# A change to a kernel

A Trainium2 kernel in Tile. Each change is traced through the code before it is run; then its result is given, and at the end why.

## The inputs

From the reference program:

~~~python
D_MODEL = 1024
BATCH = 1
SEQ = 512
DEPTH = 1
HEAD_DIM = 64
SWA_HEADS = 8
SWA_KV_HEADS = 2
SWA_GROUP = SWA_HEADS // SWA_KV_HEADS
WINDOW = 128
DIFF_HEADS = 4
DIFF_VDIM = 2 * HEAD_DIM
BLOCK = 128
D_FF = 2816
CONV_WIDTH = 3
RMS_EPS = 1e-6
NEG_INF = -1e30
SWA_Q = SWA_HEADS * HEAD_DIM
SWA_KV = SWA_KV_HEADS * HEAD_DIM
DIFF_QK = DIFF_HEADS * 2 * HEAD_DIM
DIFF_V = DIFF_HEADS * DIFF_VDIM
IN_COLS = SWA_Q + 2 * SWA_KV + 2 * DIFF_QK + DIFF_V + 2 * D_MODEL
kernel_name = "hybrid_swa_sink_diffattn_alibi_convffn_adaln"
_drawn_inputs = setup_inputs
def setup_inputs(seed: int = 0) -> dict:
    key = jax.random.key(seed)
    ks = jax.random.split(key, 20)
    nrm = lambda k, shape, s: jax.random.normal(k, shape, jnp.float32) * s
    D = D_MODEL
    return {
        "x": nrm(ks[0], (BATCH, SEQ, D), 1.0),
        "c": nrm(ks[1], (BATCH, D), 1.0),
        "w_ada": nrm(ks[2], (DEPTH, D, 6 * D), 0.5 * D ** -0.5),
        "b_ada": nrm(ks[3], (DEPTH, 6 * D), 0.02),
        "norm1_g": 1.0 + nrm(ks[4], (DEPTH, D), 0.02),
        "w_in": nrm(ks[5], (DEPTH, D, IN_COLS), D ** -0.5),
        "swa_sinks": nrm(ks[6], (DEPTH, SWA_HEADS), 1.0),
        "diff_lambda": nrm(ks[7], (DEPTH, 4, HEAD_DIM), 0.1),
        "diff_subln_g": 1.0 + nrm(ks[8], (DEPTH, DIFF_VDIM), 0.02),
        "w_branch_swa": nrm(ks[9], (DEPTH, SWA_Q, D), SWA_Q ** -0.5),
        "w_branch_diff": nrm(ks[10], (DEPTH, DIFF_V, D), DIFF_V ** -0.5),
        "w_out": nrm(ks[11], (DEPTH, D, D), D ** -0.5),
        "norm2_g": 1.0 + nrm(ks[12], (DEPTH, D), 0.02),
        "w_up": nrm(ks[13], (DEPTH, D, 2 * D_FF), D ** -0.5),
        "conv_w": nrm(ks[14], (DEPTH, CONV_WIDTH, D_FF), CONV_WIDTH ** -0.5),
        "conv_b": nrm(ks[15], (DEPTH, D_FF), 0.02),
        "w_down": nrm(ks[16], (DEPTH, D_FF, D), D_FF ** -0.5),
        "final_g": 1.0 + nrm(ks[17], (D,), 0.02),
    }
def setup_inputs(seed=0):
    import zlib
    import numpy as np
    out = dict(_drawn_inputs(seed))
    spreads = {}
    factors = {'norm1_g': 8.0,
     'swa_sinks': 100.505,
     'diff_lambda': 3.973,
     'diff_subln_g': 27.309,
     'norm2_g': 8.0,
     'conv_b': 22.233,
     'final_g': 24.826}
    for name, (base, spread) in spreads.items():
        noise = np.random.default_rng([zlib.crc32(name.encode()), seed]).standard_normal(out[name].shape)
        drawn = base * np.exp(spread * noise) if base else spread * noise
        out[name] = __import__('jax').numpy.asarray(drawn.astype(out[name].dtype))
    for name, factor in factors.items():
        out[name] = (out[name] * factor).astype(out[name].dtype)
    return out
~~~

## The kernel

This version passes the check below. Parts that the changes do not touch are left out, as marked.

~~~python
from contextlib import ExitStack
import concourse.bass as bass
import concourse.tile as tile
from concourse import mybir
from concourse.masks import make_identity
from concourse._compat import with_exitstack
F32 = mybir.dt.float32
F32R = mybir.dt.float32r
AF = mybir.ActivationFunctionType
ALU = mybir.AluOpType
PSUM = bass.MemoryType.PSUM
P = 128
D = 1024
S = 512
KT = D // P
NT = S // P
DFF = 2816
FT = DFF // P
EPS = 1e-6
NEG = -1e30
LAM_INIT = 0.2
SWA_PAIRS = 4
DIFF_HEADS = 4
WB = 3
HP = 100000
ST = 6
ADA_LAG = 1
ADA_EVERY = 8
ADA_EASY = 20
ADA_START = 4
V_LAG = 13
STAT_LAG = 10
NORM_LAG = 16
SWA_FILL = (2, 2, 5, 2, 2, 2, 2, 3)
DIFF_FILL = (3, 2, 4, 2)
WARM = 14
GROUPS = ((0,), (1,), (2,), (3,), (4,), (5,), (6,), (7,))
AC_CUT = 7
MOD_AT = 2
COL_KA = 512
COL_VA = 640
COL_QD = 768
COL_KD = 1280
COL_VD = 1792
COL_GA = 2304
COL_GD = 3328
# ... lines 47 to 69 left out
):
# ... lines 71 to 73 left out
    def pool(name, bufs=1, space=None, stack=ctx):
        kw = {} if space is None else {"space": space}
        return stack.enter_context(tc.tile_pool(name=name, bufs=bufs, reuse_waits="tile", **kw))
    cpool = pool("const")
    big = pool("big")
    wp = pool("w")
    ps = pool("ps", space=PSUM)
    def bank(tag, bufs, shape, name, dt=F32):
        return ps.tile(shape, dt, tag=tag, bufs=bufs, name=name)
    def fbank(name):
        return bank("f", 2, [P, S], name)
    def sbank(name, shape=(P, S)):
        return bank("s", 3, list(shape), name)
    def tbank(name, shape=(P, S)):
        return bank("t", 2, list(shape), name)
    def vbank(name):
        return bank("v", 1, [P, S], name)
    def raw_tile(shape, name):
        return wp.tile(shape, F32, tag="raw", bufs=4, name=name)
    def split_pair(raw, shape, name):
        hi = wp.tile(shape, F32R, tag="whi", bufs=WB, name=name + "_h")
        lo = wp.tile(shape, F32R, tag="wlo", bufs=WB, name=name + "_l")
        split(hi, lo, raw)
        return hi, lo
    def split(hi, lo, src):
        nc.scalar.copy(hi, src)
        nc.vector.tensor_sub(lo, src, hi.bitcast(F32))
    def mm3(o, lh, ll, rh, rl, start, stop):
        nc.tensor.matmul(o, lh, rh, start=start, stop=False)
        nc.tensor.matmul(o, lh, rl, start=False, stop=False)
        nc.tensor.matmul(o, ll, rh, start=False, stop=stop)
    def mm3_rows(groups):
        for a, b, start, stop in ((0, 0, True, False), (0, 1, False, False), (1, 0, False, True)):
            for o, lhs, rhs in groups:
                nc.tensor.matmul(o, lhs[a], rhs[b], start=start, stop=stop)
    ident = cpool.tile([P, P], F32, name="ident")
    make_identity(nc, ident)
    ones = cpool.tile([P, P], F32, name="ones")
    nc.gpsimd.memset(ones, 1.0)
    warm = cpool.tile([P, 1], F32, name="warm")
    nc.vector.memset(warm, 0.0)
    nc.scalar.activation(warm, warm, AF.Exp)
    mhalf = cpool.tile([P, 4], F32, name="mhalf")
    nc.gpsimd.memset(mhalf, -0.5)
    qsc = cpool.tile([P, 4], F32, name="qsc")
# ... lines 119 to 121 left out
    dsw = cpool.tile([P, 256], F32, name="dsw")
# ... lines 123 to 125 left out
    ddf = cpool.tile([P, 512], F32, name="ddf")
    nc.gpsimd.iota(ddf, [[1, 512]], base=-384, channel_multiplier=-1, allow_small_or_imprecise_dtypes=True)
    nc.gpsimd.affine_select(ddf, ddf, [[-1, 512]], ALU.is_ge, NEG, base=384, channel_multiplier=1)
    crow8 = cpool.tile([8, P], F32, name="crow8")
    nc.sync.dma_start(crow8, c.rearrange("o (a p) -> (o a) p", p=P))
    NR = 16 + 8 + 1
    rows = cpool.tile([NR, P], F32, name="rows")
# ... lines 133 to 135 left out
    crow = cpool.tile([88, P], F32, name="crow")
    sink = cpool.tile([P, 8], F32, name="sink")
    lamv = cpool.tile([P, 4, 64], F32, name="lamv")
    pc8 = tbank("pc8", (P, 8))
    nc.tensor.transpose(pc8, crow8, ident[:8, :8])
    def rstd_start(ssq, n, d, wpool, plus=None):
        ms = wpool.tile([P, n], F32, tag="rs_a", bufs=3, name="ms")
        if plus is None:
            nc.vector.tensor_scalar(ms, ssq, 1.0 / d, EPS, ALU.mult, ALU.add)
        else:
            nc.vector.scalar_tensor_tensor(ms, ssq, 1.0 / d, plus, ALU.mult, ALU.add)
        r0 = wpool.tile([P, n], F32, tag="rs_c", bufs=3, name="r0")
        nc.gpsimd.tensor_tensor(r0, ms, mhalf[:, :n], ALU.pow)
        return ms, r0
    def rstd_end(dst, ms, r0, n, wpool):
        t = wpool.tile([P, n], F32, tag="rs_b", bufs=3, name="rt")
        if n == 1:
            nc.vector.scalar_tensor_tensor(t, r0, r0, ms, ALU.mult, ALU.mult)
        else:
            nc.vector.tensor_mul(t, r0, r0)
            nc.vector.tensor_mul(t, t, ms)
        nc.vector.scalar_tensor_tensor(dst, t, -3.0, r0, ALU.add, ALU.mult)
    def rstd_m2(dst, ssq, n, d, wpool, plus=None):
        rstd_end(dst, *rstd_start(ssq, n, d, wpool, plus), n, wpool)
    def parts_of(n):
        a = big.tile([P, 6, S], F32R, tag=f"h{n}A", name=f"hT{n}A")
        b = big.tile([P, 2, S], F32R, tag=f"h{n}B", name=f"hT{n}B")
        return [a[:, k] for k in range(6)] + [b[:, k] for k in range(2)]
# ... lines 164 to 166 left out
    xn = pp.tile([P, NT, D], F32, name="xn")
    groups = GROUPS
    adaw, w0 = {}, {}
    def load_ada(g):
        k, m = g[0], len(g)
        aw = pp.tile([P, 2, KT, m * P], F32, tag="adaw", bufs=2, name=f"adaw{k}")
        for j, base in ((0, D), (1, 0)):
            nc.sync.dma_start(
                aw[:, j], wada[:, base + k * P : base + (k + m) * P].rearrange("(a p) n -> p a n", p=P)
            )
        adaw[k] = aw
# ... lines 178 to 180 left out
    for g in groups:
        if g[0]:
            load_ada(g)
        for k in g:
            r = raw_tile([P, 768], f"w0_{k}")
            nc.sync.dma_start(r, win[k * P : (k + 1) * P, 0:768])
            w0[k] = r
# ... lines 188 to 193 left out
    DONE = (0, 4, 2, 5, 1, 3)
# ... lines 195 to 197 left out
    cs = cpool.tile([P, 8], F32, name="cs")
# ... lines 199 to 204 left out
    cols = cpool.tile([P, NR], F32, name="cols")
# ... lines 206 to 211 left out
    def ac_ops(gi, lo, hi):
        g = groups[gi]
        if lo == 0:
            ac[gi] = [pp.tile([P, 2, len(g) * P], F32, tag=f"ac{b}", bufs=2, name=f"ac{gi}_{b}") for b in range(2)]
# ... lines 216 to 224 left out
    def reduce_mod(gi):
        pas = []
        for i, k in enumerate(groups[gi]):
            pa = tbank(f"pa{k}", (P, 2))
            for j in range(2):
                nc.tensor.matmul(
                    pa[:, j : j + 1], ac[gi][0][:, j, i * P : (i + 1) * P], ones[:, 0:1], start=True, stop=True
                )
            pas.append(pa)
        return pas
    def finish_mod(gi, pas):
        for k, pa in zip(groups[gi], pas):
            m = pp.tile([P, 16], F32, tag="mod", bufs=3, name=f"mod{k}")
            nc.vector.scalar_tensor_tensor(
                m[:, 0:1], pa[:, 0:1], bsc1[:, k : k + 1], n1g[:, k : k + 1], ALU.add, ALU.mult
            )
            nc.vector.tensor_add(m[:, 1:2], pa[:, 1:2], bsh[:, k : k + 1])
            mods[k] = m
    def w0_views(k):
        wh, wl = wts[k]
        return [
            a.rearrange(f, **n)
            for a, f, n in (
                (w0[k][:, 0:512], "p (a i d) -> p i a d", dict(a=2, i=4)),
                (wh[:, 0:512], "p (i a d) -> p i a d", dict(i=4, a=2)),
                (wl[:, 0:512], "p (i a d) -> p i a d", dict(i=4, a=2)),
            )
        ]
    def split_hi(k):
        pl, nb = (wp, WB) if k % 2 == 0 else (pp, 2)
        wh = pl.tile([P, 768], F32R, tag="whi", bufs=nb, name=f"w0h{k}")
        wl = pl.tile([P, 768], F32R, tag="wlo", bufs=nb, name=f"w0l{k}")
        wts[k] = (wh, wl)
        rq, wq, lq = w0_views(k)
        nc.scalar.copy(wq, rq)
        nc.scalar.copy(wh[:, 512:768], w0[k][:, 512:768])
    def split_lo(k, part):
        wh, wl = wts[k]
        if part == 0:
            rq, wq, lq = w0_views(k)
            nc.vector.tensor_tensor(lq, rq, wq.bitcast(F32), ALU.subtract)
        else:
            nc.vector.tensor_sub(wl[:, 512:768], w0[k][:, 512:768], wh[:, 512:768].bitcast(F32))
    hfs, pts = {}, {}
    def h_turn(k):
        pts[k] = tbank(f"xt{k}")
        for t in range(NT):
            nc.tensor.transpose(pts[k][:, t * P : (t + 1) * P], xn[:, t, k * P : (k + 1) * P], ident)
    def h_tile(k):
        hf = pp.tile([P, S], F32, tag="hf", bufs=2, name=f"hf{k}")
        for dst in (hTh[k], hf):
            nc.scalar.activation(dst, pts[k], AF.Identity, bias=mods[k][:, 1:2], scale=mods[k][:, 0:1])
        hfs[k] = hf
    def h_low(k):
        nc.vector.tensor_sub(hTl[k], hfs[k], hTh[k].bitcast(F32))
    def mm_k(k, part):
        wh, wl = wts[k]
        last = k == KT - 1
        if last and part == 2:
            return
        for i in DONE:
            for p in (1, 2) if last and part else (part,):
                lhs, rhs = ((wh, hTh), (wl, hTh), (wh, hTl))[p]
                nc.tensor.matmul(
                    acc6[i], lhs[:, i * P : (i + 1) * P], rhs[k], start=k == 0 and p == 0, stop=last and p == 2
                )
    def keep_warm(n):
        for i in range(n):
            nc.tensor.matmul(acc6[5][:, :P], ident, ones, start=True, stop=True)
    keep_warm(WARM)
    ac_ops(0, 0, KT)
    rst = pp.tile([P, NT], F32, name="rst")
    half = [None] * NT
    def stat(t):
        sq = pp.tile([P, D], F32, tag="sq", bufs=1, name=f"sq{t}")
        ss = pp.tile([P, 1], F32, tag="ss", bufs=4, name=f"ss{t}")
        nc.scalar.activation(sq, xn[:, t], AF.Square, accum_out=ss)
        half[t] = rstd_start(ss, 1, D, pp)
    HEAD = 256
    def normalise(t):
        rstd_end(rst[:, t : t + 1], *half[t], 1, pp)
        nc.vector.tensor_scalar_mul(xn[:, t, :HEAD], xn[:, t, :HEAD], rst[:, t : t + 1])
    pts[0] = tbank("xt0")
    def turn(t):
        nc.tensor.transpose(pts[0][:, t * P : (t + 1) * P], xn[:, t, 0:P], ident)
# ... lines 310 to 323 left out
    def scale_x(t):
        nc.scalar.activation(xn[:, t, HEAD:], xn[:, t, HEAD:], AF.Copy, scale=rst[:, t : t + 1])
# ... lines 326 to 359 left out
    at = ExitStack()
    ap = pool("att", stack=at)
    qa = big.tile([P, 4, 2, S], F32R, tag="qa", name="qa")
    ka = big.tile([P, 2, S], F32R, tag="kvA", name="ka")
    va = big.tile([P, 4, P], F32, tag="kvB", name="va")
    outa = [big.tile([P, 4, S], F32R, tag=f"out{g}", name=f"outa{g}") for g in "hl"]
    def evac(hi, lo, src, scale=None):
        if scale is None:
            nc.scalar.copy(hi, src)
            nc.vector.tensor_sub(lo, src, hi.bitcast(F32))
        else:
            nc.scalar.activation(hi, src, AF.Copy, scale=scale)
            nc.vector.scalar_tensor_tensor(lo, src, scale, hi.bitcast(F32), ALU.mult, ALU.subtract)
    def evac_q(i):
        evac(qa[:, i, 0], qa[:, i, 1], acc6[i], qsc[:, i : i + 1])
# ... lines 375 to 377 left out
    vT = ap.tile([P, S], F32, tag="tmp", bufs=2, name="vaT")
    nc.scalar.copy(vT, acc6[5])
    evac_q(1)
    def turn_va():
        pv = tbank("pva")
        for t in range(NT):
            nc.tensor.transpose(pv[:, t * P : (t + 1) * P], vT[:, t * P : (t + 1) * P], ident)
        nc.scalar.copy(va, pv.rearrange("p (t d) -> p t d", t=NT))
    pcv = tbank("pcv", (P, 88))
    nc.tensor.transpose(pcv, crow, ident[:88, :88])
    cv = cpool.tile([P, P], F32, name="cv")
    nc.vector.tensor_copy(cv[:, :88], pcv)
    lp = cpool.tile([P, 2, 64], F32, name="lp")
    ls = cpool.tile([P, 2], F32, name="ls")
    nlam = cpool.tile([P, 1], F32, name="nlam")
# ... lines 393 to 397 left out
    nsink = cpool.tile([P, 8], F32, name="nsink")
    nc.vector.tensor_scalar_mul(nsink, sink, -1.0)
    def load_cols(src, col, name):
        r = raw_tile([P, KT, P], name)
        nc.sync.dma_start(r, src[:, col : col + P].rearrange("(a p) n -> p a n", p=P))
        return split_pair(r, [P, KT, P], name)
    def proj(o, wts, rh, rl, sl=slice(0, S)):
        wh, wl = wts
        for k in range(KT):
            mm3(o[:, sl], wh[:, k], wl[:, k], rh[:, k, sl], rl[:, k, sl], k == 0, k == KT - 1)
# ... lines 408 to 411 left out
    def prefetch():
        while units and len(loaded) < 2:
            load, run = units.pop(0)
            loaded.append((load(), run))
    def fill(n):
        for _ in range(n):
            if not current:
                prefetch()
                if loaded:
                    wts, run = loaded.pop(0)
                    current.append(run(wts))
                    if tick[0]:
                        prefetch()
            if tick[0] == 7:
                prefetch()
            if current:
                try:
                    next(current[0])
                except StopIteration:
                    current.clear()
            for e in list(later):
                e[0] -= 1
                if e[0] <= 0:
                    later.remove(e)
                    e[1]()
            tick[0] += 1
            if tick[0] >= ADA_START and tick[0] % ADA_EVERY == 0:
                next(ada, None)
    def after(n, fn):
        later.append([n, fn])
    def steps(o, wts, rhs, nk, k0=0, cl=slice(0, P)):
        wh, wl = wts
        for k in range(nk):
            mm3(o, wh[:, k, cl], wl[:, k, cl], rhs[0][k0 + k], rhs[1][k0 + k], k == 0, k == nk - 1)
            if k < nk - 1:
                yield
# ... lines 448 to 450 left out
    def swa_scores(i, blocks):
        if 0 in blocks:
            c = pairs[i] = Pair()
            c.mx, c.nm, c.lsum, c.es = (
                ap.tile([P, 2, NT], F32, tag=t, bufs=2, name=f"{t}{i}") for t in ("mx", "nm", "lsum", "es")
            )
            c.sb = [ap.tile([P, 2, P], F32, tag="st0", bufs=2, name=f"st{i}_0")]
            c.sb += [ap.tile([P, 2, 256], F32, tag="st", bufs=ST, name=f"st{i}_{n}") for n in range(1, NT)]
# ... lines 459 to 477 left out
        for n in blocks:
            w = P if n == 0 else 2 * P
            for j in range(2):
                with tc.high_priority(offset=HP):
                    c.last = nc.vector.tensor_tensor_reduce(
                        c.sb[n][:, j, :w], sps[n // 2, j][:, n % 2, :w], dsw[:, 256 - w : 256], 1.0, -3e38, ALU.add, ALU.max,
                        c.mx[:, j, n : n + 1],
                    )
    def swa_softmax(i):
        with tc.high_priority(offset=HP):
            c = pairs[i]
            for j in range(2):
# ... lines 490 to 492 left out
                nc.scalar.activation(c.es[:, j], c.nm[:, j], AF.Exp, bias=sink[:, h : h + 1])
                for n in range(NT):
                    w = P if n == 0 else 2 * P
                    nc.scalar.activation(
                        c.sb[n][:, j, :w], c.sb[n][:, j, :w], AF.Exp, bias=c.nm[:, j, n : n + 1], scale=slope,
                        accum_out=c.lsum[:, j, n : n + 1],
                    )
                nc.vector.tensor_add(c.lsum[:, j], c.lsum[:, j], c.es[:, j])
                nc.vector.reciprocal(c.lsum[:, j], c.lsum[:, j])
                for n in range(NT):
                    w = P if n == 0 else 2 * P
                    nc.vector.tensor_scalar_mul(c.sb[n][:, j, :w], c.sb[n][:, j, :w], c.lsum[:, j, n : n + 1])
    def swa_transpose(i, j):
        c = pairs[i]
        pt = ap.tile([P, 1024], F32, tag="aTh" if j == 0 else "aTl", bufs=2, name=f"pT{i}_{j}")
        for b in range(2):
            wb = 512 if b == 0 else 384
            tp = tbank(f"tp{i}_{j}_{b}")
            for m in range(wb // P):
                kb, n = 2 * b + m // 2, 2 * b + m // 2 + m % 2
                off = (kb - max(0, n - 1)) * P
                nc.tensor.transpose(tp[:, m * P : (m + 1) * P], c.sb[n][:, j, off : off + P], ident)
            with tc.high_priority(offset=HP):
                c.copied = nc.scalar.copy(pt[:, b * 512 : b * 512 + wb], tp[:, :wb])
        c.pT.append(pt)
    def swa_values(i):
        o = vbank(f"oa{i}")
        for kb in (0, 2, 1, 3):
            w = P if kb == 3 else 2 * P
            for j in range(2):
                rows = slice(64 * j, 64 * j + 64)
                nc.tensor.matmul(
                    o[rows, kb * P : kb * P + w], va[:, kb, rows],
                    pairs[i].pT[j][:, kb * 256 : kb * 256 + w],
                    start=kb == 0, stop=kb == 3, tile_position=(0, 64 * j),
                )
        with tc.high_priority(offset=HP):
            evac(outa[0][:, i], outa[1][:, i], o)
    heads = {}
    def add_head(h):
        def q(wts):
            t = heads[h] = ap.tile([P, 6, S], F32R, tag="qkv", bufs=2, name=f"qkv{h}")
            o = fbank(f"pq{h}")
            yield from steps(o, wts, hT, KT)
            evac(t[:, 0], t[:, 1], o, 2.0 ** (2 * h - 1))
        def k(wts):
            t = heads[h]
            o = fbank(f"pk{h}")
            yield from steps(o, wts, hT, KT)
            evac(t[:, 2], t[:, 3], o)
        def v(wts):
            t = heads[h]
            o = fbank(f"pw{h}")
            yield from steps(o, wts, hT, KT)
            vT = ap.tile([P, S], F32, tag="tmp", bufs=2, name=f"vT{h}")
            nc.scalar.copy(vT, o)
            def turn():
                pv = tbank(f"pv{h}")
                for m in range(NT):
                    nc.tensor.transpose(pv[:, m * P : (m + 1) * P], vT[:, m * P : (m + 1) * P], ident)
                evac(t[:, 4], t[:, 5], pv)
            after(V_LAG, turn)
        for run, col in ((q, COL_QD), (k, COL_KD), (v, COL_VD)):
            units.append((lambda col=col: load_cols(win, col + h * P, f"w{col}_{h}"), run))
    AW = 384
    def diff_scores(*ss):
        ops = []
        for s in ss:
            h, n = divmod(s, NT)
            t = heads[h]
            w = (n + 1) * P
            if n == 0:
                firsts[h] = [sbank(f"sd{h}_{m}", (P, 2, 256)) for m in range(2)]
            sps = [
                firsts[h][m][:, n, :w] if n < 2 else (vbank if n + m == 4 else sbank)(f"sd{h}_{n}_{m}")[:, :w]
                for m in range(2)
            ]
            mm3_rows([
                (
                    sps[m],
                    [t[64 * m : 64 * m + 64, b, n * P : (n + 1) * P] for b in range(2)],
                    [t[64 * m : 64 * m + 64, 2 + b, :w] for b in range(2)],
                )
                for m in range(2)
            ])
            ops.append((s, sps, w))
        for s, sps, w in ops:
            h, n = divmod(s, NT)
            mx = ap.tile([P, 2], F32, tag="dmx", bufs=3, name=f"dmx{h}_{n}")
            pm = []
            for m in range(2):
                st = ap.tile([P, w], F32, tag="st", bufs=ST, name=f"sd{h}_{n}_{m}")
                with tc.high_priority(offset=HP):
                    nc.vector.tensor_tensor_reduce(
                        st, sps[m], ddf[:, 512 - w : 512], 1.0, -3e38, ALU.add, ALU.max, mx[:, m : m + 1]
                    )
                pm.append(st)
            scored[s] = mx, pm
    def diff_softmax(s):
        with tc.high_priority(offset=HP):
            h, n = divmod(s, NT)
            slope = 2.0 ** (-2 * (h + 1))
            mx, pm = scored[s]
            lsum = ap.tile([P, 2], F32, tag="dls", bufs=3, name=f"dls{h}_{n}")
            nc.vector.tensor_scalar_mul(mx, mx, -slope)
            for m in range(2):
                nc.scalar.activation(
                    pm[m], pm[m], AF.Exp, bias=mx[:, m : m + 1], scale=slope, accum_out=lsum[:, m : m + 1]
                )
            nc.vector.reciprocal(lsum, lsum)
            nc.vector.tensor_mul(lsum[:, 1:2], lsum[:, 1:2], nlam)
            nc.vector.tensor_scalar_mul(pm[1], pm[1], lsum[:, 1:2])
            nc.vector.scalar_tensor_tensor(pm[0], pm[0], lsum[:, 0:1], pm[1], ALU.mult, ALU.add)
            probs[s] = pm[0]
    def diff_transpose(s):
        h, n = divmod(s, NT)
        if n == 0:
            aTs[h] = [ap.tile([P, 1664], F32R, tag=g, bufs=2, name=f"{g}{h}") for g in ("aTh", "aTl")]
        tp = tbank(f"td{h}_{n}")
        for k in range(n + 1):
            nc.tensor.transpose(tp[:, k * P : (k + 1) * P], probs[s][:, k * P : (k + 1) * P], ident)
        hi, lo = (a.rearrange("p (b q) -> p b q", q=P)[:, n : 4 * n + 1 : 3] for a in aTs[h])
        with tc.high_priority(offset=HP):
            evac(hi, lo, tp[:, : (n + 1) * P].rearrange("p (k q) -> p k q", q=P))
    def diff_values(h):
        t, (aTh, aTl) = heads[h], aTs[h]
        o = vbank(f"od{h}")
        for k in range(NT):
            q0 = k * P
            mm3(
                o[:, q0:], t[:, 4, k * P : (k + 1) * P], t[:, 5, k * P : (k + 1) * P],
                aTh[:, k * AW + q0 : k * AW + 512], aTl[:, k * AW + q0 : k * AW + 512],
                k == 0, k == NT - 1,
            )
        sq = ap.tile([P, S], F32, tag="tmp", bufs=2, name=f"sq{h}")
        of = ap.tile([P, S], F32, tag="of", bufs=2, name=f"of{h}")
        nc.scalar.activation(sq, o, AF.Square)
        nc.scalar.activation(of, o, AF.Copy, scale=sublnc)
        def stats():
            pss = tbank(f"pss{h}", (P, NT))
            for n in range(NT):
                nc.tensor.matmul(pss[:, n : n + 1], sq[:, n * P : (n + 1) * P], ones[:, 0:1], start=True, stop=True)
            rs = ap.tile([P, NT], F32, tag="drs", bufs=2, name=f"drs{h}")
            rstd_m2(rs, pss, NT, P, ap)
            def spread():
                rb = tbank(f"rb{h}")
                for n in range(NT):
                    nc.tensor.transpose(rb[:, n * P : (n + 1) * P], rs[:, n : n + 1].to_broadcast([P, P]), ident)
                nc.vector.tensor_mul(of, of, rb)
                split(outd[0][:, h], outd[1][:, h], of)
            after(NORM_LAG, spread)
        after(STAT_LAG, stats)
    mod_rows = tc.dram_tile([4, D], F32, name="mod_rows")
    def ada_load(idx, hf, k):
        c0 = (2 + idx) * D + hf * S
        r = raw_tile([P, 2, S], f"ra{idx}{hf}_{k}")
        nc.sync.dma_start(r, wada[k * P : (k + 2) * P, c0 : c0 + S].rearrange("(a p) n -> p a n", p=P))
        return r
    def ada_rows():
        todo = [(idx, hf, k) for idx in range(4) for hf in range(2) for k in range(0, KT, 2)]
        r = ada_load(*todo[0])
        yield
        for (idx, hf, k), job in zip(todo, todo[1:] + [None]):
            nxt = ada_load(*job) if job else None
            if k == 0:
                ac = big.tile([P, S], F32, tag=("sq2", "g2b1")[hf], name=f"arow{idx}{hf}")
            with tc.high_priority(offset=HP // 2) if tick[0] > ADA_EASY else ExitStack():
                for a in range(2):
                    cc = cs[:, k + a : k + a + 1]
                    if k + a == 0:
                        nc.vector.tensor_scalar_mul(ac, r[:, a], cc)
                    else:
                        nc.vector.scalar_tensor_tensor(ac, r[:, a], cc, ac, ALU.mult, ALU.add)
            if k == KT - 2:
                after(ADA_LAG, lambda idx=idx, hf=hf, ac=ac: ada_spread(idx, hf, ac))
            r = nxt
            yield
    def ada_spread(idx, hf, ac):
        pr = tbank(f"pr{idx}{hf}", (P, P))
        for g in range(4):
            gs = slice(32 * g, 32 * g + 32)
            nc.tensor.matmul(
                pr[gs], ones[:, gs], ac[:, g * P : (g + 1) * P], start=True, stop=True, tile_position=(0, 32 * g)
            )
        row = big.tile([P, P], F32, tag="g2b0", name=f"row{idx}{hf}")
        nc.scalar.copy(row, pr)
        nc.gpsimd.dma_start(
            mod_rows[idx, hf * S : (hf + 1) * S].rearrange("(g n) -> g n", g=4), row[0:P:32]
        )
    pair_w = {}
    def add_gate_a(j):
        def gate(wts):
            o = fbank(f"pga{j}")
            yield from steps(o, wts, hT, KT)
            nc.scalar.activation(ta[:, j], o, AF.Tanh, scale=0.5)
        def load():
            if j % 2 == 0:
                r = raw_tile([P, 4, 2 * P], f"wba{j}")
                for a in range(2):
                    nc.sync.dma_start(
                        r[64 * a : 64 * a + 64],
                        wba[256 * a : 256 * a + 256, j * P : (j + 2) * P].rearrange("(i p) n -> p i n", p=64),
                    )
                pair_w["a"] = split_pair(r, [P, 4, 2 * P], f"wba{j}")
            return pair_w["a"]
        def branch(wts):
            o = fbank(f"pA{j}")
            rhs = [[outa[b][:, k] for k in range(4)] for b in range(2)]
            yield from steps(o, wts, rhs, 4, cl=slice(j % 2 * P, j % 2 * P + P))
            nc.vector.scalar_tensor_tensor(ta[:, j], ta[:, j], 1.0, o, ALU.add, ALU.mult)
        units.append((lambda: load_cols(win, COL_GA + j * P, f"wga{j}"), gate))
        units.append((load, branch))
    pairs, firsts, scored, probs, aTs = {}, {}, {}, {}, {}
    ada = ada_rows()
    add_head(0)
    add_head(1)
    fill(SWA_FILL[0])
    swa_scores(0, (0, 1))
    with tc.issue_after(pairs[0].last.ins):
        fill(SWA_FILL[1])
        swa_scores(0, (2, 3))
    with tc.issue_after(pairs[0].last.ins):
        swa_softmax(0)
        fill(1)
        evac_q(3)
        turn_va()
        fill(SWA_FILL[2] - 1)
    for i in range(SWA_PAIRS):
        more = i + 1 < SWA_PAIRS
        fill(SWA_FILL[3])
        if more:
            swa_scores(i + 1, range(NT))
        swa_transpose(i, 0)
        fill(SWA_FILL[4])
        swa_transpose(i, 1)
        fill(SWA_FILL[5])
        if more:
            with tc.issue_after(pairs[i].copied.ins):
                swa_softmax(i + 1)
        fill(SWA_FILL[6])
        swa_values(i)
        fill(SWA_FILL[7])
    while units or loaded or current:
        fill(1)
    outd = [big.tile([P, 4, S], F32R, tag=f"kv{x}", name=f"outd{x}") for x in "AB"]
    ta = big.tile([P, KT, S], F32, tag="qa", name="ta")
    for j in range(2):
        add_gate_a(j)
    diff_scores(0, 1)
    diff_softmax(0)
    diff_softmax(1)
    fill(DIFF_FILL[0])
    for s in range(4 * DIFF_HEADS):
        h, n = divmod(s, NT)
        if n == 0 and 0 < h < 3:
            add_head(h + 1)
        elif s == 12:
            add_gate_a(2)
            add_gate_a(3)
        fill(DIFF_FILL[1])
        nxt = (s + 1, s + 2) if n % 2 and s < 15 else ()
        if nxt:
            diff_scores(*nxt)
        fill(DIFF_FILL[2])
        diff_transpose(s)
        for z in nxt:
            diff_softmax(z)
        if n == 0 and h:
            diff_values(h - 1)
            fill(DIFF_FILL[3])
    for j in range(4, KT):
        add_gate_a(j)
    fill(1)
    diff_values(DIFF_HEADS - 1)
    while units or loaded or current:
        fill(1)
    at.close()
    bp = pool("mlp")
    def gpart(i, shape, name, dt=F32):
        return bp.tile(shape, dt, tag=f"gT{i}", name=name)
    mg = [[bp.tile([P, 2, S], F32R, tag="gx", bufs=5, name=f"mg{i}{b}") for b in "hl"] for i in range(2)]
    mg += [[bp.tile([P, 2, S], F32R, tag="gx", bufs=5, name="mg2h"), bp.tile([P, 2, S], F32R, tag="y", name="mg2l")]]
    mg += [[bp.tile([P, 2, S], F32R, tag="fgb", name="mg3h"), gpart(5, [P, 2, S], "mg3l", F32R)]]
    mgh, mgl = ([mg[k // 2][b][:, k % 2] for k in range(KT)] for b in range(2))
    tdall = gpart(2, [P, 3, S], "tdall")
    tds = {}
    def add_gate_d(j):
        def gate(wts):
            o = fbank(f"pgd{j}")
            yield from steps(o, wts, hT, KT)
            tds[j] = tdall[:, j % 3]
            nc.scalar.activation(tds[j], o, AF.Tanh, scale=0.5)
        units.append((lambda: load_cols(win, COL_GD + j * P, f"wgd{j}"), gate))
    def add_merge(j):
        def load():
            if j % 2 == 0:
                r = raw_tile([P, 4, 2 * P], f"wbd{j}")
                nc.sync.dma_start(r, wbd[:, j * P : (j + 2) * P].rearrange("(i p) n -> p i n", p=P))
                wb = gpart(3, [P, 2, 4, 2 * P], f"wbd{j}", F32R)
                wh, wl = wb[:, 0], wb[:, 1]
                split(wh, wl, r)
                pair_w["d"] = wh, wl
            return pair_w["d"]
        def branch(wts):
            o = sbank(f"pB{j}")
            rhs = [[outd[b][:, k] for k in range(4)] for b in range(2)]
            yield from steps(o, wts, rhs, 4, cl=slice(j % 2 * P, j % 2 * P + P))
            td = tds[j]
            nc.vector.scalar_tensor_tensor(td, td, 1.0, o, ALU.add, ALU.mult)
            nc.vector.tensor_add(td, td, ta[:, j])
            split(mgh[j], mgl[j], td)
        units.append((load, branch))
    for j in range(KT):
        add_gate_d(j)
        if j:
            add_merge(j - 1)
    add_merge(KT - 1)
    while units or loaded or current or later:
        fill(1)
    for _ in ada:
        fill(1)
    while later:
        fill(1)
    man.close()
    def brow(dst, src):
        nc.gpsimd.dma_start(dst, src.partition_broadcast(P))
    TAIL = 3
    xnp = [gpart(i, [P, 2, D], f"xn{i}") for i in range(2)]
# ... lines 821 to 826 left out
    m2 = bp.tile([40, P], F32, name="m2")
# ... lines 828 to 832 left out
    c2 = bp.tile([P, 40], F32, name="c2")
# ... lines 834 to 838 left out
    x1 = big.tile([P, NT, D], F32, tag="qa", name="x1")
    for t in range(NT):
        nc.sync.dma_start(x1[:, t], xd[t * P : (t + 1) * P, :])
    def eight(name):
        return [
            [tbank(name + "0"), tbank(name + "1")],
            [fbank(name + "2"), fbank(name + "3")],
            [sbank(name + "4"), sbank(name + "5")],
            [sbank(name + "6"), vbank(name + "7")],
        ]
    def load_rows(src, k, name, gate):
        r = raw_tile([P, D], name)
        nc.sync.dma_start(r, src[k * P : (k + 1) * P, :])
        nc.vector.tensor_mul(r, r, gate)
        return split_pair(r, [P, D], name)
    def tok_proj(acc, lh, ll, wts, nk, done, half_done=None):
        def step(k, t, hfs=(0, 1)):
            wh, wl = wts[k]
            a = lh(k)[:, t * P : (t + 1) * P]
            b = ll(k)[:, t * P : (t + 1) * P]
            for hf in hfs:
                sl = slice(hf * S, (hf + 1) * S)
                nc.tensor.matmul(acc[t][hf], a, wh[:, sl], start=k == 0, stop=False)
                nc.tensor.matmul(acc[t][hf], a, wl[:, sl], start=False, stop=False)
            for hf in hfs:
                sl = slice(hf * S, (hf + 1) * S)
                nc.tensor.matmul(acc[t][hf], b, wh[:, sl], start=False, stop=k == nk - 1)
# ... lines 866 to 875 left out
    bh = big.tile([P, 3, 4, 256], F32R, tag="hhA", name="bh")
    bl = big.tile([P, 3, 4, 256], F32R, tag="hlA", name="bl")
# ... lines 878 to 880 left out
    def add_and_stat(acc, dst, x, wpool, name):
        ss = []
        for hf in range(2):
            sl = slice(hf * S, (hf + 1) * S)
            nc.vector.tensor_add(dst[:, sl], x[:, sl], acc[hf])
            sq = wpool.tile([P, S], F32, tag="sq2", bufs=1, name=f"sq{name}{hf}")
            s1 = wpool.tile([P, 1], F32, tag="ss2", bufs=8, name=f"ss{name}{hf}")
# ... lines 888 to 891 left out
        rs = wpool.tile([P, 1], F32, tag="rs2", bufs=4, name=f"rs{name}")
        rstd_m2(rs, ss[1], 1, D, wpool, plus=ss[0])
        return rs
    NPR, H = FT // 2, S // 2
    upw = wup.rearrange("(h a p) n -> p h a n", h=2, a=4)
    def upblock(J, m, h):
        c0 = m * DFF + 2 * J * P
        return upw[:, h, :, c0 : c0 + 2 * P]
    early_w = [
        big.tile([P, 2, 4, 256], F32R, tag=g, name=f"early{i}") for i, g in enumerate(("kvA", "kvB", "outh", "outl"))
    ]
    W, R = {}, {}
    def load_raw(dst, blocks):
        nc.sync.dma_start(dst, upblock(*blocks[0]))
        for blk in blocks[1:]:
            nc.gpsimd.dma_start(dst, upblock(*blk), accum_op=ALU.add)
        return dst
    def gx4(name):
        return bp.tile([P, 4, 256], F32, tag="gx", bufs=5, name=name)
    def load_a(J, h):
        R[J, "a1%d" % (h + 1)] = load_raw(raw_tile([P, 4, 256], f"wa{J}_{h}"), [(J, 0, h)])
    def load_s1(J):
        R[J, "s1"] = load_raw(gx4(f"s1_{J}"), [(J, 1, 0), (J, 1, 1)])
    def load_s3(J):
        R[J, "s3"] = load_raw(gx4(f"s3_{J}"), [(J, 1, 0), (J, 0, 0)])
    def load_a22(J):
        R[J, "a22"] = load_raw(gx4(f"a22_{J}"), [(J, 1, 1)])
    SRC = dict(p1="a11", m5="s1", m6="s1", p2="a12", m7="s3", p3="s1", p4="a22")
    def sum_w(J, name):
        src = R[J, SRC[name]]
        nc.vector.tensor_add(src, src, R[J, "a11" if name == "m6" else "a12"])
    def cast_w(J, name):
        W[J, name] = [
            wp.tile([P, 4, 256], F32R, tag=g, bufs=WB, name=f"{name}_{J}_{g}") for g in ("whi", "wlo")
        ]
        nc.scalar.copy(W[J, name][0], R[J, SRC[name]])
    def low_w(J, name):
        hi, lo = W[J, name]
        nc.vector.tensor_sub(lo, R[J, SRC[name]], hi.bitcast(F32))
    def prep(J, name, dst=None):
        if dst is not None:
            split(dst[0], dst[1], R[J, SRC[name]])
            W[J, name] = dst
            return
        if name in ("m6", "p3"):
            sum_w(J, name)
        cast_w(J, name)
        low_w(J, name)
# ... lines 940 to 949 left out
    tt = [
        big.tile([P, 2, 4, 256], F32R, tag=g, name=f"t{i + 1}") for i, g in enumerate(("kvA", "kvB", "outh", "outl"))
    ]
    b11, b21 = (big.tile([P, 4, 256], F32, tag=f"h{g}B", name=f"braw{n}") for g, n in (("h", "11"), ("l", "21")))
# ... lines 954 to 957 left out
    T = dict(
# ... lines 959 to 962 left out
    def psum(J, name):
        if name in ("m5", "p3"):
            b, h = bV, J % 2
        elif name == "p2":
            b, h = bX, J % 2
        else:
            b, h = (bU0, bU1)[J % 2], J // 2 % 2
        return [b[u][:, h * H : (h + 1) * H] for u in range(2)]
    av = {}
    def mul_slot(J, name, us=(0, 1)):
        o = psum(J, name)
        wh, wl = W[J, name]
        bh_, bl_ = T[name]
        for u in us:
            cu = slice(u * P, (u + 1) * P)
            for k in range(4):
                for x, (w, b) in enumerate(((wh, bh_), (wh, bl_), (wl, bh_))):
                    nc.tensor.matmul(
                        o[u], w[:, k, cu], b[:, k], start=name in ("p1", "m5", "p2") and k == 0 and x == 0,
                        stop=k == 3 and x == 2, skip_group_check=True,
                    )
    def conv_bias(J, u):
        j = 2 * J + u
        nc.scalar.activation(grow(j), av[J][:, u], AF.Identity, bias=cv[:, 66 + j : 67 + j], scale=cv[:, 44 + j : 45 + j])
    def conv_taps(J, u):
        j, a, cc = 2 * J + u, av[J][:, u], grow(2 * J + u)
        nc.vector.scalar_tensor_tensor(cc[:, 1:], a[:, : S - 1], cv[:, 22 + j : 23 + j], cc[:, 1:], ALU.mult, ALU.add)
        nc.vector.scalar_tensor_tensor(cc[:, 2:], a[:, : S - 2], cv[:, j : j + 1], cc[:, 2:], ALU.mult, ALU.add)
    def conv_gelu(J, u):
        nc.scalar.activation(grow(2 * J + u), grow(2 * J + u), AF.Gelu)
    def conv(J, u):
        conv_bias(J, u)
        conv_taps(J, u)
        conv_gelu(J, u)
    def behind(J, name):
        o = [] if name == "c22" else psum(J, name)
        g2 = g22[:, J % 2] if name in ("m5", "m7", "c22") else None
        if name == "p1":
            av[J] = big.tile([P, 2, S], F32, tag=("hhB", "hlB")[J % 2], name=f"a{J}")
        a = av[J]
        lo, hi = slice(0, H), slice(H, S)
        for u in range(2):
            cc = grow(2 * J + u)
            if name == "p1":
                nc.scalar.copy(a[:, u, lo], o[u])
            elif name == "m5":
                nc.scalar.copy(g2[:, u], o[u])
            elif name == "m6":
                nc.scalar.copy(a[:, u, hi], o[u])
            elif name == "p2":
                nc.vector.tensor_add(a[:, u, lo], a[:, u, lo], o[u])
# ... lines 1014 to 1023 left out
    def out_step(t, k, hfs=(0, 1)):
        wh, wl = wo[k]
        a, b = (m[k][:, t * P : (t + 1) * P] for m in (mgh, mgl))
        for hf in hfs:
            sl = slice(hf * S, (hf + 1) * S)
            nc.tensor.matmul(oacc[t][hf], a, wh[:, sl], start=k == 0, stop=False)
            nc.tensor.matmul(oacc[t][hf], a, wl[:, sl], start=False, stop=False)
        for hf in hfs:
            sl = slice(hf * S, (hf + 1) * S)
            nc.tensor.matmul(oacc[t][hf], b, wh[:, sl], start=False, stop=k == KT - 1)
    ssq, r2, xns = {}, {}, {}
    def add_x(t, hf):
        sl = slice(hf * S, (hf + 1) * S)
        nc.vector.tensor_add(x1[:, t, sl], x1[:, t, sl], oacc[t][hf])
    def square2(t, hfs=(0, 1)):
        for hf in hfs:
            sq = big.tile([P, S], F32, tag="sq2", name=f"sqo{t}{hf}")
            ssq[t, hf] = bp.tile([P, 1], F32, tag="ss2", bufs=8, name=f"sso{t}{hf}")
            nc.scalar.activation(sq, x1[:, t, hf * S : (hf + 1) * S], AF.Square, accum_out=ssq[t, hf])
    def norm_a(t):
        nc.vector.tensor_scalar(ssq[t, 0], ssq[t, 0], 1.0 / D, EPS, ALU.mult, ALU.add)
        r2[t] = rstd_start(ssq[t, 1], 1, D, bp, plus=ssq[t, 0])
    def norm_b(t):
        rs = bp.tile([P, 1], F32, tag="rs2", bufs=4, name=f"rso{t}")
        rstd_end(rs, *r2[t], 1, bp)
        xns[t] = xnp[t // 2][:, t % 2]
        return rs
    def norm_c(t, rs):
        nc.vector.tensor_scalar_mul(xns[t], x1[:, t], rs)
    def norm_halves(t, rs):
        nc.vector.tensor_scalar_mul(xns[t][:, :S], x1[:, t, :S], rs)
        nc.scalar.activation(xns[t][:, S:], x1[:, t, S:], AF.Copy, scale=rs)
    def turn2(t, g):
        tp = tbank(f"th{t}_{g}", (P, 2, 256))
        for kk in range(2):
            for u in range(2):
                nc.tensor.transpose(
                    tp[:, kk, u * P : (u + 1) * P], xns[t + u][:, (2 * g + kk) * P : (2 * g + kk + 1) * P], ident
                )
        return tp
    def mod_one(dst, tp, g, kk, on_vector=False):
        k = 2 * g + kk
        if on_vector:
            nc.vector.tensor_scalar(dst[:, kk], tp[:, kk], a2c[:, k : k + 1], s2c[:, k : k + 1], ALU.mult, ALU.add)
        else:
            nc.scalar.activation(dst[:, kk], tp[:, kk], AF.Identity, bias=s2c[:, k : k + 1], scale=a2c[:, k : k + 1])
    def ks(g):
        return slice(2 * (g % 2), 2 * (g % 2) + 2)
    def early(g, part):
        src = (b11, b21)[g // 2][:, ks(g)]
        hi, lo = bh[:, g // 2, ks(g)], bl[:, g // 2, ks(g)]
        if part == "act":
            mod_one(src, tps[g], g, 0)
        elif part == "vec":
            mod_one(src, tps[g], g, 1, True)
        elif part == "hi":
            nc.scalar.copy(hi, src)
        else:
            nc.vector.tensor_sub(lo, src, hi.bitcast(F32))
    def hi_t(i, src, q=slice(0, 4)):
        nc.scalar.copy(tt[i][:, 0, q], src[:, q])
    def lo_t(i, src, q=slice(0, 4)):
        nc.vector.tensor_sub(tt[i][:, 1, q], src[:, q], tt[i][:, 0, q].bitcast(F32))
# ... lines 1087 to 1093 left out
    def hi_early(i):
        nc.scalar.copy(W[1, f"p{i}"][0], R[1, f"a1{i}"])
    def lo_early(i, q):
        hi, lo = W[1, f"p{i}"]
        V.tensor_sub(lo[:, q], R[1, f"a1{i}"][:, q], hi[:, q].bitcast(F32))
# ... lines 1099 to 1165 left out
    def grow(j):
        return gT[j // 4][:, j % 4]
    g2b = [big.tile([P, S], F32, tag=f"g2b{hf}", name=f"g2b{hf}") for hf in range(2)]
    fgb = bp.tile([P, D], F32, tag="fgb", name="fgbr")
    pairs2 = bp.tile([P, 2 * S], F32, tag="y", name="pairs2")
# ... lines 1171 to 1200 left out
    behind(0, "p1")
    nc.scalar.copy(bh[:, 2], b22)
    low_w(0, "m6")
    lo_t(1, t1n, q0)
# ... lines 1205 to 1284 left out
    slots = [(J, n) for J in range(2, NPR) for n in ("p1", "m5", "m6", "p2", "m7", "p3", "p4")][1:]
# ... lines 1286 to 1292 left out
    for i, (J, name) in enumerate(slots):
# ... lines 1294 to 1307 left out
        if i == 20:
            g2bias = bp.tile([P, D], F32, tag="gx", bufs=5, name="g2bias")
# ... lines 1310 to 1326 left out
    cbuf = [big.tile([P, 2048], F32, tag=g, name=f"chain_{g}") for g in ("kvA", "kvB", "outh", "outl")]
# ... lines 1328 to 1331 left out
    s2 = big.tile([P, NPR, H], F32, tag="hhA", name="s2")
    s4 = big.tile([P, NPR, H], F32, tag="hlA", name="s4")
    second = {g: big.tile([P, 2, S], F32, tag=t, name=f"b22_{g}") for g, t in enumerate(("hhB", "hlB"))}
# ... lines 1335 to 1337 left out
    def wblock(g, a, hf):
        return wd4[:, grp[g][0] : grp[g][1], a, hf * S : (hf + 1) * S]
    def ablock(g, a, hf):
        return gT4[g][:, :, a, hf * H : (hf + 1) * H]
    def streamed(g):
        r = raw_tile([P, grp[g][1] - grp[g][0], S], f"b21_{g}")
        nc.sync.dma_start(r, wblock(g, 1, 0))
        return r
    def seconds(g):
        if g not in second:
            second[g] = raw_tile([P, grp[g][1] - grp[g][0], S], f"b22_{g}")
        nc.sync.dma_start(second[g], wblock(g, 1, 1))
        return second[g]
    def thirds(g):
        return second[g]
    for g in range(len(grp)):
        nc.sync.dma_start(chain[g], wblock(g, 0, 0))
    def chained(g):
        return chain[g]
    def add_s2(g):
        nc.vector.tensor_add(s2[:, grp[g][0] : grp[g][1]], ablock(g, 0, 1), ablock(g, 0, 0))
    def add_s4(g):
        sl = slice(*grp[g])
        nc.vector.tensor_sub(s4[:, sl], s2[:, sl], ablock(g, 1, 0))
    def add_s3(g):
        nc.vector.tensor_sub(ablock(g, 0, 1), s2[:, slice(*grp[g])], ablock(g, 1, 1))
# ... lines 1364 to 1374 left out
    def square(t, hf):
        sq = big.tile([P, S], F32, tag="sq2", name=f"sqd{t}{hf}")
        s1 = bp.tile([P, 1], F32, tag="ss2", bufs=8, name=f"ssd{t}{hf}")
        nc.scalar.activation(sq, x1[:, t, hf * S : (hf + 1) * S], AF.Square, accum_out=s1)
        parts[t, hf] = s1
    def stat_start(t):
        a, b = parts[t, 0], parts[t, 1]
        nc.vector.tensor_scalar(a, a, 1.0 / D, EPS, ALU.mult, ALU.add)
        parts[t] = rstd_start(b, 1, D, bp, plus=a)
    def stat_end(t):
        rs = bp.tile([P, 1], F32, tag="rs2", bufs=4, name=f"rsd{t}")
        rstd_end(rs, *parts[t], 1, bp)
        return rs
    def res(t, hf):
        return x1[:, t, hf * S : (hf + 1) * S]
    def gate(hf):
        return g2b[hf]
    def after_pass(name):
        V = nc.vector
        two = range(2)
        if name == "m1":
            for u in two:
                nc.scalar.copy(m1[:, u], dX[u])
        elif name == "m6":
            for u in two:
# ... lines 1400 to 1412 left out
                def add(u=u):
                    V.tensor_add(res(2 + u, 1), res(2 + u, 1), e2[:, u])
                    square(2 + u, 1)
                yield add
            for u in two:
                def gain(u=u):
                    V.tensor_mul(e2[:, u], res(2 + u, 1), fgb[:, S:])
                    stat_start(u)
# ... lines 1421 to 1427 left out
                def add(u=u):
                    V.tensor_add(res(u, 1), res(u, 1), e[:, u])
                    square(u, 1)
# ... lines 1431 to 1437 left out
                def add(u=u):
                    V.tensor_add(res(u, 0), res(u, 0), m1[:, u])
                    square(u, 0)
# ... lines 1441 to 1443 left out
    def last_mul(u, sl=slice(0, S)):
        nc.vector.tensor_mul(m1[:, u, sl], dW[u][:, sl], gate(0)[:, sl])
    def last_add(u, sl=slice(0, S)):
        nc.vector.tensor_add(res(2 + u, 0)[:, sl], res(2 + u, 0)[:, sl], m1[:, u, sl])
        sq = big.tile([P, S], F32, tag="sq2", name=f"sqe{u}_{sl.start}")
        s1 = bp.tile([P, 1], F32, tag="ss2", bufs=8, name=f"sse{u}_{sl.start}")
        nc.scalar.activation(sq[:, sl], res(2 + u, 0)[:, sl], AF.Square, accum_out=s1)
        return s1
    def last_gain(u, sl=slice(0, S)):
        nc.vector.tensor_mul(m1[:, u, sl], res(2 + u, 0)[:, sl], fgb[:, sl])
    def partial(s1, plus=EPS):
        nc.vector.tensor_scalar(s1, s1, 1.0 / D, plus, ALU.mult, ALU.add)
        return s1
    def last_scale(u, rs):
        nc.vector.tensor_scalar_mul(res(2 + u, 0), m1[:, u], rs)
        nc.sync.dma_start(od[(2 + u) * P : (3 + u) * P, :S], res(2 + u, 0))
    def last_scale2(u, rs, q):
        nc.scalar.activation(res(2 + u, 1), e2[:, u], AF.Copy, scale=rs)
        q.dma_start(od[(2 + u) * P : (3 + u) * P, S:], res(2 + u, 1))
    def last_rows(todo):
# ... lines 1464 to 1484 left out
        rs0 = bp.tile([P, 1], F32, tag="rs2", bufs=4, name="rse0")
# ... lines 1486 to 1493 left out
        rs1 = bp.tile([P, 1], F32, tag="rs2", bufs=4, name="rse1")
# ... lines 1495 to 1499 left out
    def prepare(i, g):
        name, _, w_of, a_of, add, extra = passes[i]
        n = grp[g][1] - grp[g][0]
        w = w_of(g)
        wh = wp.tile([P, n, S], F32R, tag="whi", bufs=WB, name=f"{name}wh{g}")
        wl = wp.tile([P, n, S], F32R, tag="wlo", bufs=WB, name=f"{name}wl{g}")
        ax = bp.tile([P, 2, n, H], F32R, tag="gx", bufs=5, name=f"{name}a{g}")
# ... lines 1507 to 1527 left out
    NG = len(grp)
    HOLD = 3
    EACH = {3: (0, 2, 2, 2, 1, 1), 4: (0, 0, 1, 1, 2, 2), 5: (0, 0, 2, 2, 2, 2), 6: (0, 0, 2, 2, 2, 2)}
# ... lines 1531 to 1547 left out
_INS = [
# ... lines 1549 to 1551 left out
_OUTS = [((1, 512, 1024), "float32")]
def kernel(**inputs):
# ... lines 1554 to 1558 left out
    for name in _INS:
        a = _np.ascontiguousarray(inputs[name])
        arrays[f"in_{name}_dram"] = a
        args.append(nc.dram_tensor(f"in_{name}_dram", a.shape, mybir.dt.from_np(a.dtype), kind="ExternalInput").ap())
    for i, (shape, dtype) in enumerate(_OUTS):
        dt = mybir.dt.from_np(_np.dtype(dtype))
        args.append(nc.dram_tensor(f"out_{i}_dram", shape, dt, kind="ExternalOutput").ap())
    with tile.TileContext(nc) as tc:
        kernel_body(tc, *args)
    r = _run(nc, [arrays], core_ids=[0])
    return r.results[0]["out_0_dram"]
~~~

## The check

Each version is built for the chip and then run in the instruction-level simulator with its race detector on. The run must end, and the outputs must be finite and agree with the reference within bounds. A version can fail by a data race, a semaphore race, a deadlock, NaN or inf, wrong values, a read of memory that it has not written, or a refusal by the build. The simulator fills memory that was never written with NaN and refuses most reads of bytes that still belong to an earlier tile. Tile gives a tile its slot at its first write; tiles of one tag take their slots in the order in which the code first writes them, while other ready work may be reordered; a deadlock over slots is found when the kernel is built.

## Change 1, to the kernel above

~~~diff
--- before.py
+++ after.py
@@ -545,7 +545,8 @@
             o = fbank(f"pw{h}")
             yield from steps(o, wts, hT, KT)
             vT = ap.tile([P, S], F32, tag="tmp", bufs=2, name=f"vT{h}")
-            nc.scalar.copy(vT, o)
+            with tc.high_priority(offset=HP):
+                nc.scalar.copy(vT, o)
             def turn():
                 pv = tbank(f"pv{h}")
                 for m in range(NT):
@@ -645,7 +646,7 @@
     mod_rows = tc.dram_tile([4, D], F32, name="mod_rows")
     def ada_load(idx, hf, k):
         c0 = (2 + idx) * D + hf * S
-        r = raw_tile([P, 2, S], f"ra{idx}{hf}_{k}")
+        r = big.tile([P, 2, S], F32, tag=("hhB", "hlB")[k // 2 % 2], name=f"ra{idx}{hf}_{k}")
         nc.sync.dma_start(r, wada[k * P : (k + 2) * P, c0 : c0 + S].rearrange("(a p) n -> p a n", p=P))
         return r
     def ada_rows():
@@ -675,7 +676,8 @@
                 pr[gs], ones[:, gs], ac[:, g * P : (g + 1) * P], start=True, stop=True, tile_position=(0, 32 * g)
             )
         row = big.tile([P, P], F32, tag="g2b0", name=f"row{idx}{hf}")
-        nc.scalar.copy(row, pr)
+        with tc.high_priority(offset=HP):
+            nc.scalar.copy(row, pr)
         nc.gpsimd.dma_start(
             mod_rows[idx, hf * S : (hf + 1) * S].rearrange("(g n) -> g n", g=4), row[0:P:32]
         )
~~~

### Trace

1. Hunks in order.
   - Hunk 1: `nc.scalar.copy(vT, o)` in the head's `v` unit is raised by `HP`. It reads an `f` bank and writes tag `tmp` (2 bufs).
   - Hunk 2: `ada_load` takes its [P, 2, S] F32 tile (4096 bytes per partition) from `big` instead of tag `raw` (4 bufs). The tags are `hhB` for k = 0, 4 and `hlB` for k = 2, 6; `big = pool("big")` gives one slot per tag.
   - Hunk 3: `nc.scalar.copy(row, pr)` is raised by `HP`. It reads a `t` bank and writes `g2b0`.

2. Hunk 1: can the raised copy pass its producer? It reads `o`, which the `steps` matmuls write, and Tile tracks that read-after-write. Priority chooses only among ready work. `turn` still reads `vT` after it. Operands and shapes are unchanged, so this hunk closes.

3. Hunk 3: `row` is written from `pr` and then read by `nc.gpsimd.dma_start(... row[0:P:32])`. Both dependences are tracked whatever the priority. ScalarE may read PSUM, as the Trainium skill's PSUM page states. It closes.

4. Hunk 2, size: `parts_of` makes `b = big.tile([P, 2, S], F32R, tag=f"h{n}B")`, also 4096 bytes. No growth follows.

5. Who owns `hhB` and `hlB` at that time? `parts_of` returns the six `h{n}A` slices followed by two `h{n}B` slices, so entries 6 and 7 live in the B tile. The later code names the same tags through `tag=f"h{g}B"` for g in "h", "l". The calls of `parts_of` are left out, but `h_tile` writes `hTh[k]`, `h_low` writes `hTl[k]`, and the projections run `steps(o, wts, hT, KT)`, whose k = 6 and 7 read `rhs[0][6]`, `rhs[0][7]` and the low halves. Those are the B tiles.

6. When is the last of these reads? `add_head(2)`, `add_head(3)`, every `add_gate_a` and every `add_gate_d` call `steps(o, wts, hT, KT)`. The last is `pgd7`, after `at.close()`. A tile's release depends on all its accessors, so the one `hhB` slot is free only after `pgd7`.

7. When is the first new tile written? `ada` advances when `tick >= 4` and `tick % 8 == 0`. At tick 8 it loads job 0 (k = 0, `hhB`); at 16 job 1 (k = 2, `hlB`) and processes job 0; at 24 and 32 it continues; at 40 it processes k = 6 and queues `ada_spread(0, 0)`, which runs at tick 41. All of this is long before `pgd7` in the code. The first DMA must therefore wait for the release of hT's B tile.

8. Could the scheduler simply delay all the ada work until after `pgd7`? That requires no hT reader to depend on it. `ada_spread` first writes `pr00` from `tbank`, tag `t`, and tiles of one tag are first written in code order. So every `t` tile after `pr00` waits for `pr00`, which needs `ac`, which needs the DMA.

9. Which `t` tiles follow? The lead-in has fills 2 + 2 + 1 + 4 = 9 ticks and each SWA pair has 2 + 2 + 2 + 2 + 3 = 11. Pair 2 ends at tick 42, so `pr00` (tick 41) precedes `tp3_0_0`. `swa_transpose(3, 0)` is stuck, hence `pT` of pair 3, hence `outa[...][:, 3]`.

10. Does that reach an hT reader? `add_gate_a(0)` and `(1)` queue `pga0`, `pA0`, `pga1`, `pA1` on tag `f` (2 bufs). `pA0` and `pA1` read `outa` at k = 3, so neither can finish or release its bank. Both `f` banks are then held, and `pq2` of `add_head(2)` cannot get one. `pq2` reads hT entries 6 and 7, so the B tiles are never released. Likewise `pv1` (head 1's v ends near tick 48, plus 13) sits behind `pr00`.

11. The ring is: `ra00_0` waits for the `hhB` release; that waits for `pq2` and later; `pq2` waits for an `f` bank held by `pA0`/`pA1`; those wait for `outa` pair 3; that waits for `tp3_0_0` behind `pr00`; `pr00` waits for `ra00_0`. Could stale data be read instead? No, since the slot is not granted before release.

12. Remaining place: `ac` in `sq2`/`g2b1` and the `mod_rows` DMAs are unchanged, and add no exit from the ring.

13. Hunks 1 and 3 are harmless reorderings. Hunk 2 puts a streaming buffer in the single slot of a tile still read by later projections, and the `t` order closes a cycle on every schedule. The forecast is a deadlock over slots, found at build.

Verdict before the run: it deadlocks (chance of passing: 3 in 100).

### Result

The version deadlocked.

~~~text
DeadlockException: Deadlock detected!
Tile ra00_0_821 (needed by I-822, InstDMACopy from kernel.py::650) is waiting for a slot of tag 'hhB' of pool 'big' (bufs=1); all of that tag's slots are held by hThB_113.
Tile ra00_2_948 (needed by I-949, InstDMACopy from kernel.py::650) is waiting for a slot of tag 'hlB' of pool 'big' (bufs=1); all of that tag's slots are held by hTlB_115.
Tile wga1_h_1416 (needed by I-1418, InstTensorCopy from kernel.py::99) is waiting for a slot of tag 'whi' of pool 'w' (bufs=3); all of that tag's slots are held by w1792_1_h_1071, wba0_h_1410, wga0_h_1403.
Tile w768_3_1895 (needed by I-1896, InstDMACopy from kernel.py::402) is waiting for a slot of tag 'raw' of pool 'w' (bufs=4); all of that tag's slots are held by w1280_2_1644, w1792_2_1650, w768_2_1638, wga1_1414.
If the tiles on a line above must be live at the same time, raise bufs= for their tag or give some of them another tag.
  line 1568, in kernel: with tile.TileContext(nc) as tc:
~~~

## Why change 1 failed

Another version passed the same check. Against the failing version:

~~~diff
--- before.py
+++ after.py
@@ -646,7 +646,7 @@
     mod_rows = tc.dram_tile([4, D], F32, name="mod_rows")
     def ada_load(idx, hf, k):
         c0 = (2 + idx) * D + hf * S
-        r = big.tile([P, 2, S], F32, tag=("hhB", "hlB")[k // 2 % 2], name=f"ra{idx}{hf}_{k}")
+        r = raw_tile([P, 2, S], f"ra{idx}{hf}_{k}")
         nc.sync.dma_start(r, wada[k * P : (k + 2) * P, c0 : c0 + S].rearrange("(a p) n -> p a n", p=P))
         return r
     def ada_rows():
@@ -764,7 +764,7 @@
             fill(DIFF_FILL[3])
     for j in range(4, KT):
         add_gate_a(j)
-    fill(1)
+    fill(4)
     diff_values(DIFF_HEADS - 1)
     while units or loaded or current:
         fill(1)
~~~

The rule is in the message: the one `hhB` slot is "held by hThB_113" and the one `hlB` slot by `hTlB_115`. The change put the `ada_load` tiles `ra00_0` and `ra00_2` on those tags. `parts_of` puts entries 6 and 7 of hT in the B tiles, and every `steps(o, wts, hT, KT)` reads them, last in the gate of `add_gate_d(7)`.

The first load comes at tick 8 (taking `tick` to start at 0; its line is left out). `ada_spread(0, 0)` comes in the 41st fill, and its `pr00` takes tag `t` ahead of `tp3_0_0`, since pair 2 ends at tick 42. `pr00` needs `ac`, which needs the DMA. So pair 3's transposes stop, `outa` never gets its fourth part, and `pA0` cannot finish. The message agrees: `wba0_h_1410` stays in `whi`, `wga1_h_1416` waits behind it, and `w768_3_1895` waits for `raw`. Why `w1792_1_h_1071` and `wga0_h_1403` are also still held is not shown. The hT readers that would free the B tiles are never reached.

The repair's `r = raw_tile([P, 2, S], f"ra{idx}{hf}_{k}")` cures this: `raw` has four slots, and one that an `ada_load` tile takes is free again after its two multiply steps.

On a chip. The build stops while the instructions are being ordered, so no program exists and nothing reaches a chip.

The trace in hindsight. The forecast was right. Steps 5 to 9 decided it, and the message confirms the `hhB` and `hlB` holders. Recounted, 9 + 3 × 11 = 42 and the spread in the 41st fill both hold.

Step 10 is false at "Both `f` banks are then held": `wga1_h_1416` never got a `whi` slot, so `pga1` had no weights, and `pA1`, first written after it on tag `f`, held no bank. Step 11 repeats it in "an `f` bank held by `pA0`/`pA1`". Besides `hhB` and `hlB`, the printed shortages are `whi` and `raw`, with no `f` line.

Step 5 rested on left-out calls of `parts_of`; the holders' names settle that. Step 9 assumed `tick` starts at 0.

To carry over. When a streamed load is moved to a tag with one slot, find the last reader of the tile already there, then check whether the load's own consumers sit earlier in another shared tag, here `t`, than work that those readers need.
